# A change to a kernel

A Trainium2 kernel in Tile. Each change is traced through the code before it is run; then its result is given, and at the end why.

## The inputs

From the reference program:

~~~python
D_MODEL = 1024
BATCH = 1
SEQ = 1024
DEPTH = 1
N_BRANCH = 3
A_WIDTH = D_MODEL
A_GROUPS = 4
A_CHUNK = 128
B_HEADS = 8
B_HEAD_DIM = 64
B_WIDTH = B_HEADS * B_HEAD_DIM
Q_BLOCK = 128
C_HEADS = 8
C_HEAD_DIM = 64
C_WIDTH = C_HEADS * C_HEAD_DIM
C_DECAY_LORA = 64
C_AAA_LORA = 64
C_MV_LORA = 32
C_GATE_LORA = 128
C_GN_EPS = 64e-5
D_FF = ((8 * D_MODEL // 3 + 255) // 256) * 256
A_COLS = 2 * A_WIDTH
B_COLS = 3 * B_WIDTH + B_HEADS
C_COLS = 3 * C_WIDTH + C_DECAY_LORA + C_AAA_LORA + C_GATE_LORA
G_COLS = N_BRANCH * D_MODEL
IN_COLS = A_COLS + B_COLS + C_COLS + G_COLS
IN_SPLITS = (A_COLS, A_COLS + B_COLS, A_COLS + B_COLS + C_COLS)
B_SPLITS = (B_WIDTH, 2 * B_WIDTH, 3 * B_WIDTH)
C_SPLITS = (C_WIDTH, 2 * C_WIDTH, 3 * C_WIDTH, 3 * C_WIDTH + C_DECAY_LORA,
            3 * C_WIDTH + C_DECAY_LORA + C_AAA_LORA)
NORM_EPS = 1e-6
LN_EPS = 1e-5
kernel_name = 'hybrid_gated_gmlp_fox_rwkv7'
_first_inputs = setup_inputs
_narrow_inputs = setup_inputs
~~~

The reference program's inputs, by name, type and shape:

~~~text
x: float32 [1, 1024, 1024]
norm_mix: float32 [1, 1024]
w_in: float32 [1, 1024, 8456]
gate_bias: float32 [1, 3, 1024]
a_ln_g: float32 [1, 1024]
a_ln_b: float32 [1, 1024]
a_w_s: float32 [1, 4, 128, 128]
a_b_s: float32 [1, 4, 128]
b_f_bias: float32 [1, 8]
c_mu: float32 [1, 1792]
c_w0: float32 [1, 512]
c_w_up: float32 [1, 64, 512]
c_a0: float32 [1, 512]
c_a_up: float32 [1, 64, 512]
c_g_up: float32 [1, 128, 512]
c_k_k: float32 [1, 512]
c_k_a: float32 [1, 512]
c_r_k: float32 [1, 8, 64]
c_lnx_g: float32 [1, 512]
c_lnx_b: float32 [1, 512]
c_v0: float32 [0, 512]
c_v_down: float32 [0, 512, 32]
c_v_up: float32 [0, 32, 512]
p_a: float32 [1, 1024, 1024]
p_b: float32 [1, 512, 1024]
p_c: float32 [1, 512, 1024]
w_out: float32 [1, 1024, 1024]
norm_ffn: float32 [1, 1024]
w_gate_up: float32 [1, 1024, 5632]
w_down: float32 [1, 2816, 1024]
norm_final: float32 [1024]
~~~

## The kernel

This version passes the check below. Parts that the changes do not touch are left out, as marked.

~~~python
from contextlib import ExitStack
import concourse.bass as bass
import concourse.tile as tile
from concourse import mybir
from concourse.masks import make_identity
from concourse._compat import with_exitstack
F32 = mybir.dt.float32
F32R = mybir.dt.float32r
AF = mybir.ActivationFunctionType
ALU = mybir.AluOpType
PSUM = bass.MemoryType.PSUM
DRAM = bass.MemoryType.DRAM
P = 128
S = 1024
D = 1024
KT = D // P
NT = S // P
HALF = 512
A_COLS, B_COLS, C_COLS = 2048, 1544, 1792
B0 = A_COLS
C0 = A_COLS + B_COLS
G0 = C0 + C_COLS
HD = 64
CH = 64
NC8 = HALF // CH
DFF = 2816
FT = DFF // P
E_HALF = 0.6065306597126334
NORM_EPS = 1e-6
# ... lines 30 to 42 stand in the diff
T_BEGIN, T_FINISH = 25.0, 48.0
PAR_ROWS = [("norm_mix", 8), ("norm_ffn", 8), ("gate_bias", 24), ("c_mu", 14), ("c_w0", 4), ("c_a0", 4),
            ("c_k_k", 4), ("c_k_a", 4), ("c_r_k", 4), ("c_lnx_g", 4), ("c_lnx_b", 4), ("a_ln_g", 8)]
PAR_OFF = {}
_o = 0
for _n, _c in PAR_ROWS:
    PAR_OFF[_n] = _o
    _o += _c
NPAR = _o
def tile_pool(tc, **kw):
    return tc.tile_pool(reuse_waits="tile", **kw)
@with_exitstack
def kernel_body(ctx: ExitStack, tc: tile.TileContext, a: dict, out: bass.AP):
    nc = tc.nc
    x = a["x"][0]
    w_in = a["w_in"][0]
    p_a, p_b, p_c = a["p_a"][0], a["p_b"][0], a["p_c"][0]
    w_out, w_gu, w_dn = a["w_out"][0], a["w_gate_up"][0], a["w_down"][0]
    const = ctx.enter_context(tc.tile_pool(name="const", bufs=1))
    dram = ctx.enter_context(tc.tile_pool(name="dram", bufs=1, space=DRAM))
    ident = const.tile([P, P], F32, name="ident")
    make_identity(nc, ident)
# ... lines 65 to 73 left out
    cq = const.tile([P, NT, 8], F32, name="cq")
    stats = const.tile([P, NT, 4, 6], F32, name="stats")
    wpool = ctx.enter_context(tile_pool(tc, name="w", bufs=1))
    gstack = ctx.enter_context(ExitStack())
    gps = gstack.enter_context(tile_pool(tc, name="gps", bufs=2, space=PSUM))
# ... lines 79 to 81 left out
    lrpool = lrst.enter_context(tile_pool(tc, name="lw", bufs=1))
    hp_stack = ExitStack()
    hpool = hp_stack.enter_context(tile_pool(tc, name="h", bufs=1, side="right"))
# ... lines 85 to 89 left out
    x_in = [{(i, b): fx.tile([P, 2, 256], F32, name="x_in", tag="piece", bufs=22) for b in (0, 2, 1, 3) for i in range(2)} for _ in range(2)]
    def load_x(half, n):
        for (i, b), xt in list(x_in[half].items())[n:n + 4]:
# ... lines 93 to 99 left out
    for q, (n, c) in enumerate(PAR_ROWS):
# ... lines 101 to 105 left out
    nc.tensor.transpose(pps, prow, ident[:NPAR, :NPAR])
    nc.vector.tensor_copy(par, pps)
    omu = const.tile([P, 14], F32, name="omu")
    nc.vector.tensor_scalar(omu, par[:, PAR_OFF["c_mu"]:PAR_OFF["c_mu"] + 14], -1.0, 1.0, op0=ALU.mult, op1=ALU.add)
    oka = const.tile([P, 4], F32, name="oka")
    nc.vector.tensor_scalar(oka, par[:, PAR_OFF["c_k_a"]:PAR_OFF["c_k_a"] + 4], -1.0, 1.0, op0=ALU.mult, op1=ALU.add)
    def w_split(raw, shape):
        hi = wpool.tile([P] + shape, F32R, name="w_hi", tag="w_hi", bufs=2)
        lo = wpool.tile([P] + shape, F32R, name="w_lo", tag="w_lo", bufs=2)
        nc.scalar.copy(hi, raw)
        nc.gpsimd.tensor_tensor(lo, raw, hi.bitcast(F32), ALU.subtract)
        return hi, lo
    def w_cols(w, c, kt=KT):
        raw = wpool.tile([P, kt, P], F32, name="w_raw", tag="w_raw", bufs=2)
        nc.sync.dma_start(raw, w[:, c:c + P].rearrange("(kt p) c -> p kt c", p=P))
        return w_split(raw, [kt, P])
    def w_block(w, c, k0, nk, n=256):
        raw = wpool.tile([P, nk, n], F32, name="w_raw", tag="w_raw", bufs=2)
        nc.sync.dma_start(raw, w[k0 * P:(k0 + nk) * P, c:c + n].rearrange("(kt p) c -> p kt c", p=P))
        return w_split(raw, [nk, n])
    def mm3(ps, lhs, rhs, first, last):
        nc.tensor.matmul(ps, lhs[0], rhs[0], start=first, stop=False)
        nc.tensor.matmul(ps, lhs[0], rhs[1], start=False, stop=False)
        nc.tensor.matmul(ps, lhs[1], rhs[0], start=False, stop=last)
    def gemm_t(ps, wt, act_hi, act_lo, half, kts=KT):
        sl = slice(half * HALF, (half + 1) * HALF)
        hi, lo = wt
        for kt in range(kts):
            mm3(ps, (hi[:, kt, :], lo[:, kt, :]), (act_hi[kt][:, sl], act_lo[kt][:, sl]), kt == 0, kt == kts - 1)
    def gemm_rows(banks, w, c, k0, kts, act_hi, act_lo, t0=0):
        k1 = 0
        while k1 < kts:
            nk = 4 if (kts - k1) % 4 == 0 else (kts - k1 + 1) // 2
            hi, lo = w_block(w, c, k0 + k1, nk)
# ... lines 140 to 146 left out
    def forget_tail(pool, pspool, z):
        u = pool.tile([P, NT, 8], F32, name="zu")
        nc.scalar.activation(u, z, AF.Abs)
        nc.scalar.activation(u, u, AF.Exp, scale=-1.0)
        nc.scalar.activation(u, u, AF.Ln, bias=1.0)
# ... lines 152 to 154 left out
        prev = 0.0
        for half in range(2):
            ps = pspool.tile([P, HALF], F32, name="ps_z", tag="m")
            for t in range(4):
                nc.tensor.transpose(ps[0:8, t * P:(t + 1) * P], z[:, 4 * half + t, :], ident)
            cc = pool.tile([P, HALF], F32, name="cc", tag="gt", bufs=2)[0:8]
            nc.vector.tensor_tensor_scan(cc, one8.to_broadcast([8, HALF]), ps[0:8], prev, op0=ALU.mult, op1=ALU.add)
            prev = cc[:, HALF - 1:HALF]
            nc.sync.dma_start(c_d[:, half * HALF:(half + 1) * HALF], cc)
            ps = pspool.tile([P, 4, 8], F32, name="cq_ps", tag="m")
            for t in range(4):
                nc.tensor.transpose(ps[:, t, :], cc[:, t * P:(t + 1) * P], ident[0:8, 0:8])
            nc.vector.tensor_copy(cq[:, 4 * half:4 * half + 4, :], ps)
# ... lines 168 to 171 left out
    def pieces_of(order):
        count = {}
        for n in order:
            if n in "0123":
                yield from ((k, (int(n),)) for k in "krv")
                continue
            count[n] = count.get(n, -1) + 1
            yield n, count[n]
    def projections(order, pool, stats=None, pspool=None, own=None):
        pieces = list(pieces_of(order)) + [None]
        def row_block(kind, j, k):
            c, n = (B0 + 1280, 264) if kind == "F" else ((D if kind == "v" else B0 + 1024) + 256 * j, 256)
            return w_block(w_in, c, 4 * k, 4, n)
        def is_row(kind, j):
            return kind in "FVv" and not isinstance(j, tuple)
        def fetch(p):
            if p is not None:
                return row_block(*p, 0) if is_row(*p) else w_cols(w_in, column_of(*p))
        nxt = fetch(pieces[0])
        for n, (kind, j) in enumerate(pieces[:-1]):
            w = nxt
            if not is_row(kind, j):
                nxt = fetch(pieces[n + 1])
                carry = None
                for half in range(2):
                    sl = slice(half * HALF, (half + 1) * HALF)
                    ps = gps.tile([P, HALF], F32, name="ps_g", tag="g")
                    for kt in range(KT):
                        mm3(ps, (w[0][:, kt, :], w[1][:, kt, :]), (h_hi[kt][:, sl], h_lo[kt][:, sl]), kt == 0, kt == KT - 1)
                        if kt < KT - 1:
                            yield
                    gt = pool.tile([P, HALF], F32, name="gt", tag="gt", bufs=2)
# ... lines 204 to 207 left out
                    else:
                        if kind == "u":
                            nc.scalar.activation(gt, ps, AF.Gelu_apprx_tanh)
                        else:
                            nc.scalar.copy(gt, ps)
                        dst, r0 = {"q": q_d, "k": k_d, "u": u_d, "g": gate_d}[kind], j * P
                    nc.sync.dma_start(dst[r0:r0 + P, sl], gt)
# ... lines 215 to 218 left out
            if kind == "F":
                fb = pool.tile([P, 1, 8], F32, name="fb")
                nc.gpsimd.dma_start(fb.rearrange("p u h -> p (u h)"), a["b_f_bias"][0].partition_broadcast(P))
                z = pool.tile([P, NT, 8], F32, name="z")
            for t2 in range(NT // 2):
                banks = [gps.tile([P, width], F32, name="ps_r", tag="g") for _ in range(2)]
                for kb in range(2):
                    hi, lo = blocks[kb]
                    for i in range(2):
                        ts = slice((2 * t2 + i) * P, (2 * t2 + i + 1) * P)
                        for kt in range(4):
                            mm3(banks[i], (h_hi[4 * kb + kt][:, ts], h_lo[4 * kb + kt][:, ts]), (hi[:, kt, :], lo[:, kt, :]),
                                kb == 0 and kt == 0, kb == 1 and kt == 3)
                            if kt % 2 and (kb, i, kt) != (1, 1, 3):
                                yield
                    if t2 == 3 and kb == 0:
                        nxt = fetch(pieces[n + 1])
                gt = pool.tile([P, 2, 256], F32, name="gt", tag="gt", bufs=2)
                for i in range(2):
                    t = 2 * t2 + i
                    if kind == "v":
                        nc.scalar.activation(gt[:, i, :], banks[i], AF.Gelu_apprx_tanh)
                        nc.vector.bn_stats(stats[:, t, j, :], gt[:, i, :])
                    else:
                        nc.scalar.copy(gt[:, i, :], banks[i][:, 0:256])
                    if kind == "F":
                        nc.vector.tensor_tensor(z[:, t, :], banks[i][:, 256:264], fb[:, 0, :], ALU.add)
                dst, c = (v_d, 256 * j) if kind == "v" else (vb_d, 256 if kind == "F" else 0)
                nc.sync.dma_start(dst[2 * t2 * P:(2 * t2 + 2) * P, c:c + 256].rearrange("(j p) c -> p j c", p=P), gt)
# ... lines 248 to 259 stand in the diff
    mc_d = dram.tile([D, S], F32, name="mc_d")
    q_d = dram.tile([512, S], F32, name="q_d")
    k_d = dram.tile([512, S], F32, name="k_d")
    vb_d = dram.tile([S, 512], F32, name="vb_d")
    u_d = dram.tile([D, S], F32, name="u_d")
    v_d = dram.tile([S, D], F32, name="v_d")
    gate_d = dram.tile([3 * D, S], F32, name="gate_d")
    class Seven:
        def __init__(self, pool, npiece, ops, w, cols, done, nbuf=2):
            self.pool, self.npiece, self.w, self.cols, self.done, self.nbuf = pool, npiece, w, cols, done, nbuf
            self.B11, self.B21, self.B22, self.T1, self.T2, self.T3, self.T4 = ops
        def piece(self, name, shape=(HALF,), dtype=F32):
            return self.pool.tile([P, *shape], dtype, name=name, tag="piece", bufs=self.npiece)
        def product(self, pool, tag, w, t):
            ps = pool.tile([P, HALF], F32, name="ps_f", tag=tag)
            for k in range(4):
                mm3(ps, (w[0][:, k, :], w[1][:, k, :]), t[k], k == 0, k == 3)
            return ps
        def split(self, dst, src, eng):
            nc.scalar.copy(dst[0], src)
# ... lines 280 to 284 left out
        def fetch(self, f):
            c = self.cols(f)[0]
            g = wpool.tile([P, KT, P], F32, name="w_raw", tag="w_raw", bufs=2)
            nc.sync.dma_start(g, self.w[:, c:c + P].rearrange("(kt p) c -> p kt c", p=P))
            return g, w_split(g, [KT, P])
        def begin(self, f, fetched=None):
            g, A1 = fetched or self.fetch(f)
            u, c11 = (self.pool.tile([P, HALF], F32, name=n, tag=n, bufs=2) for n in ("u", "c11"))
            nc.scalar.copy(u, self.product(gps, "g", [w[:, 0:4] for w in A1], self.B11))
            nc.vector.tensor_tensor(c11, u, self.product(gps, "g", [w[:, 4:8] for w in A1], self.B21), ALU.add)
            return g, u, c11
        def sums(self, f, g, scratch=()):
            c = self.cols(f)[1]
            ups, scratch = [], list(scratch)
            for j in range(2):
                up = scratch.pop() if scratch else self.piece("up_raw", (4, P))
                nc.sync.dma_start(up, self.w[j * HALF:(j + 1) * HALF, c:c + P].rearrange("(kt p) c -> p kt c", p=P))
                ups.append(up)
            A11, A12, A21, A22 = g[:, 0:4], g[:, 4:8], ups[0], ups[1]
            s1, s2 = (scratch.pop() if scratch else self.piece(n, (4, P)) for n in ("s1", "s2"))
# ... lines 305 to 311 left out
            s4 = scratch.pop() if scratch else s2
            nc.vector.tensor_tensor(s4, A12, s2, ALU.subtract)
            yield self.prepared(s4)
        def rest(self, f, begun, ops, fps):
            g, u, c11 = begun
            kept = self.done(f, 0, 0, c11)
# ... lines 318 to 325 left out
            self.done(f, 1, 0, c21, kept)
            nc.vector.tensor_tensor(u, u, self.product(fps, "f", S4, self.B22), ALU.add)
            self.done(f, 1, 1, c22, self.done(f, 0, 1, u))
    class Halves(list):
        def __getitem__(self, ix):
            half = ix[1].start // HALF
            return list.__getitem__(self, half)[:, ix[1].start - half * HALF:ix[1].stop - half * HALF]
    h_part = lambda n, k, half: hpool.tile([P, HALF], F32R, name=f"h_{n}{k}{half}")
    h_hi, h_lo = ([Halves([h_part(n, k, 0), None]) for k in range(KT)] for n in ("hi", "lo"))
    def operand(pool, name):
        return [(pool.tile([P, HALF], F32R, name=f"{name}{k}_hi"), pool.tile([P, HALF], F32R, name=f"{name}{k}_lo")) for k in range(4)]
    hh = lambda k, half: tuple(h[k][:, half * HALF:(half + 1) * HALF] for h in (h_hi, h_lo))
# ... lines 338 to 342 left out
    own_d = dram.tile([12 * P, S], F32, name="own_d")
    kept_col = {}
    def gate_done(f, i, l, c, kept=None):
# ... lines 346 to 351 left out
        nc.scalar.activation(c, c, AF.Sigmoid, bias=pc("gate_bias", j))
        nc.sync.dma_start(gate_d[j * P:(j + 1) * P, l * HALF:(l + 1) * HALF], c)
    gs = Seven(fx, 22, ([hh(k, 0) for k in range(4)], [hh(4 + k, 0) for k in range(4)], B22, T1, T2, T3, T4),
               w_in, lambda f: tuple((G0 + (LATE + 2 * f + i) * P if f < NF else C0 + (EARLY[f - NF] + i) * P) for i in range(2)),
               gate_done, 1)
    lw = [lrpool.tile([P, HALF], F32, name=f"lw{i}") for i in range(2)]
    lg = [lrpool.tile([P, HALF], F32, name=f"lg{i}") for i in range(2)]
# ... lines 359 to 381 left out
    for half in range(2):
# ... lines 383 to 406 left out
        for k in range(4):
            for kt in (k, 4 + k):
# ... lines 409 to 413 left out
                if half == 0:
                    hi, lo = hh(kt, 0)
                    nc.scalar.activation(hi, ps, AF.Copy, scale=pc("norm_mix", kt))
                    nc.vector.scalar_tensor_tensor(lo, ps, pc("norm_mix", kt), hi.bitcast(F32), op0=ALU.mult, op1=ALU.subtract)
                    nc.gpsimd.tensor_tensor(b, hi.bitcast(F32), lo.bitcast(F32), ALU.add)
                else:
                    nc.scalar.activation(b, ps, AF.Copy, scale=pc("norm_mix", kt))
# ... lines 421 to 426 left out
        if half == 0:
            begun = [gs.begin(0, fetched[0])]
            first = [next(ops0)]
    begun.append(gs.begin(1, fetched[1]))
# ... lines 431 to 435 left out
    first += [next(ops0) for _ in range(2)]
    for k in range(4):
        gs.split(T4[k], b21[k], nc.vector)
    first += list(ops0)
    for k in range(4):
        B22.append([h22_tile(2 * k + i, F32R) for i in range(2)])
        gs.split(B22[k], b22[k], nc.vector)
        h_hi[4 + k].__setitem__(1, B22[k][0])
        h_lo[4 + k].__setitem__(1, B22[k][1])
    xst.close()
    with ExitStack() as st:
        fps = st.enter_context(tile_pool(tc, name="g_ps", bufs=6, space=PSUM))
        for f in range(NF + len(EARLY)):
            if 1 < f + 1 < NF + len(EARLY):
                begun.append(gs.begin(f + 1))
# ... lines 451 to 453 left out
            else:
                gs.rest(f, begun[f], list(gs.sums(f, begun[f][0])), fps)
        wts = [w_cols(w_in, C0 + ci * P) for ci in (12, 13)]
        for k in range(4):
# ... lines 458 to 462 left out
            h_hi[k].__setitem__(1, T2[k][0])
            h_lo[k].__setitem__(1, T2[k][1])
        low_rank(0, wts)
    gstage.close()
    sg_d, av_d, gl_d = (dram.tile([512, S], F32, name=n) for n in ("sg_d", "av_d", "gl_d"))
    with ExitStack() as st:
        lr = st.enter_context(tile_pool(tc, name="lr", bufs=1))
        lps = st.enter_context(tile_pool(tc, name="lr_ps", bufs=6, space=PSUM))
        def parts(name, raw, eng):
            hi, lo = (lr.tile([P, HALF], F32R, name=name + n) for n in ("_hi", "_lo"))
            nc.scalar.copy(hi, raw)
# ... lines 474 to 481 left out
        for half in range(2):
            nc.scalar.activation(lw[half][0:64, :], lw[half][0:64, :], AF.Tanh)
            nc.scalar.activation(lg[half], lg[half], AF.Sigmoid)
            lw_p, lg_p = parts(f"lw{half}", lw[half], nc.vector), parts(f"lg{half}", lg[half], nc.vector)
            ts = slice(half * HALF, (half + 1) * HALF)
            for hp in range(4):
                cs = slice(hp * P, (hp + 1) * P)
                ps_w, ps_a, ps_g = (lps.tile([P, HALF], F32, name=n, tag="l") for n in ("ps_w", "ps_a", "ps_gt"))
                for n, (i, j) in enumerate(((0, 0), (0, 1), (1, 0))):
                    for ps, rs in ((ps_w, slice(0, 64)), (ps_a, slice(64, 128))):
                        nc.tensor.matmul(ps, wa_p[i][rs, cs], lw_p[j][rs, :], start=n == 0, stop=n == 2)
                mm3(ps_g, [p[:, cs] for p in g_p], lg_p, True, True)
                for ps, bias, dst in ((ps_w, "c_w0", sg_d), (ps_a, "c_a0", av_d), (ps_g, None, gl_d)):
                    t = lr.tile([P, HALF], F32, name="lr_out", tag="lr_out", bufs=6)
                    if bias:
                        nc.scalar.activation(t, ps, AF.Sigmoid, bias=pc(bias, hp))
                    else:
                        nc.vector.tensor_copy(t, ps)
                    nc.sync.dma_start(dst[cs, ts], t)
    lrst.close()
    rwkv_branch(tc, a, locals())
    lora.close()
    def y_split(yd, yp, own=False):
        for k in range(4):
            raw = (yp if own else wpool).tile([P, S], F32, name="y_raw", tag="y_raw" if own else "w_raw", bufs=4 if own else 2)
            nc.scalar.dma_start(raw, yd[k * P:(k + 1) * P, :])
            hi = yp.tile([P, S], F32R, name="y_hi", tag="y_hi", bufs=4)
            lo = yp.tile([P, S], F32R, name="y_lo", tag="y_lo", bufs=4)
# ... lines 510 to 516 stand in the diff
        if br * KT + j < LATE:
            nc.scalar.activation(gt, gt, AF.Sigmoid, bias=pc("gate_bias", br * KT + j))
# ... lines 519 to 531 stand in the diff
    def prepare_a(sb, pool):
        ws = pool.tile([P, 4, P], F32, name="ws", tag="gt", bufs=2)
        nc.gpsimd.dma_start(ws, a["a_w_s"][0].rearrange("g t s -> t g s"))
        ps = gps.tile([P, 4, P], F32, name="ps_w", tag="g")
        for g in range(4):
            nc.tensor.transpose(ps[:, g, :], ws[:, g, :], ident)
        wsT = sb.tile([P, 4, P], F32, name="wsT")
        nc.vector.tensor_copy(wsT, ps)
        nc.gpsimd.affine_select(wsT, wsT, pattern=[[0, 4], [1, P]], compare_op=ALU.is_ge, fill=0.0, base=0, channel_multiplier=-1)
        one = sb.tile([P, 1], F32, name="one")
        nc.vector.memset(one, 1.0)
        l2 = pool.tile([2, D], F32, name="l2", tag="gt", bufs=2)
        nc.vector.memset(l2, 1.0)
        nc.gpsimd.dma_start(l2[0:1, :], a["a_ln_b"])
        r2 = pool.tile([2, 4 * P], F32, name="r2", tag="gt", bufs=2)
        nc.gpsimd.dma_start(r2[1:2, :], a["a_b_s"].rearrange("l g t -> l (g t)"))
        ps = gps.tile([P, HALF], F32, name="ps_r", tag="g")
        nc.tensor.matmul(ps[0:1, :], one, wsT.rearrange("s g t -> s (g t)"), start=True, stop=True)
        nc.vector.tensor_copy(r2[0:1, :], ps[0:1, :])
        R = sb.tile([P, 8, P], F32, name="R")
        for q in range(2):
            ps = gps.tile([P, 4, P], F32, name="ps_R", tag="g")
            for j in range(4):
                c = 4 * q + j
                nc.tensor.matmul(ps[:, j, :], l2[:, c * P:(c + 1) * P], r2[:, (c // 2) * P:(c // 2 + 1) * P], start=True, stop=True)
            nc.vector.tensor_copy(R[:, 4 * q:4 * q + 4, :], ps)
        mv = sb.tile([P, NT, 2], F32, name="mv")
        for t in range(NT):
            nc.vector.bn_aggr(mv[:, t, :], stats[:, t])
        rs = sb.tile([P, NT], F32, name="rs")
        nc.scalar.activation(rs, mv[:, :, 1], AF.Sqrt, bias=eps_l)
# ... lines 563 to 581 stand in the diff
        sb = st.enter_context(tile_pool(tc, name="a_sb", bufs=1))
# ... lines 583 to 591 stand in the diff
        yas = []
        gp = yast.enter_context(tile_pool(tc, name="a_keep", bufs=1, side="right"))
        for c in range(8):
            v = sb.tile([P, NT, P], F32, name="v", tag="v", bufs=2)
            nc.scalar.dma_start(v, v_d[:, c * P:(c + 1) * P].rearrange("(t p) c -> p t c", p=P))
            for t in range(NT):
                nc.vector.tensor_scalar(v[:, t, :], v[:, t, :], mv[:, t, 0:1], rs[:, t:t + 1], op0=ALU.subtract, op1=ALU.mult)
            hi = gp.tile([P, S], F32R, name="ya_hi", tag="ya_hi", bufs=8)
            lo = gp.tile([P, S], F32R, name="ya_lo", tag="ya_lo", bufs=8)
            for half in range(2):
                sl = slice(half * HALF, (half + 1) * HALF)
                u = sb.tile([P, 4, P], F32, name="u", tag="u", bufs=3)
                uf = u.rearrange("p n t -> p (n t)")
                nc.scalar.dma_start(uf, u_d[c * P:(c + 1) * P, sl])
# ... lines 606 to 608 left out
                mx = sb.tile([P, 4, P], F32, name="mx", tag="mx", bufs=2)
                nc.vector.scalar_tensor_tensor(mx, ps, pc("a_ln_g", c), R[:, c:c + 1, :].to_broadcast([P, 4, P]),
                                               op0=ALU.mult, op1=ALU.add)
                nc.vector.tensor_tensor(u, u, mx, ALU.mult)
                nc.scalar.copy(hi[:, sl], uf)
                nc.gpsimd.tensor_tensor(lo[:, sl], uf, hi[:, sl].bitcast(F32), ALU.subtract)
            yas.append((hi, lo))
            nc.sync.dma_start(macc[c], mc_d[c * P:(c + 1) * P, :])
            project(1, p_b, c, yb, pp, macc[c])
    mpool = mstack.enter_context(tile_pool(tc, name="m", bufs=1))
    m_hi = [mpool.tile([P, S], F32R, name=f"m_hi{k}") for k in range(KT)]
    m_lo = [mpool.tile([P, S], F32R, name=f"m_lo{k}") for k in range(KT)]
    for j in range(KT):
        project(0, p_a, j, yas, pp, macc[j], (m_hi[j], m_lo[j]))
    yast.close()
    pst.close()
    mixst.close()
    x1_d = dram.tile([S, D], F32, name="x1_d")
    act_d = {n: dram.tile([FT // 2 * P, HALF], F32, name=f"act_{n}") for n in ("A11", "A12", "A22", "S1", "S2", "S3", "S4")}
    tstack = ExitStack()
    h2pool = tstack.enter_context(tile_pool(tc, name="h2", bufs=1, side="right"))
    B11, B21 = operand(h2pool, "B11"), operand(h2pool, "B21")
    fx = tstack.enter_context(tile_pool(tc, name="fx", bufs=1, side="right"))
    x1_piece = lambda name, shape=(HALF,): fx.tile([P, *shape], F32, name=name, tag="piece", bufs=25)
    blocks = {}
    def act_done(f, i, l, c, kept=None):
# ... lines 635 to 637 left out
        nc.gpsimd.tensor_tensor(c, c, kept, ALU.mult)
# ... lines 639 to 658 left out
    with ExitStack() as st:
        xp = st.enter_context(tile_pool(tc, name="n2", bufs=1, side="right"))
        ops = st.enter_context(tile_pool(tc, name="wo_ps", bufs=4, space=PSUM))
        xps = st.enter_context(tile_pool(tc, name="n2_ps", bufs=2, space=PSUM))
        bf = [None] * KT
        for half in range(2):
# ... lines 665 to 668 left out
            for b in range(4):
                for i in range(2):
                    nc.scalar.dma_start(x1[i][b], rows_of(x, i, b))
                banks = [ops.tile([P, 2, 256], F32, name="ps_o", tag="o") for _ in range(2)]
                gemm_rows(banks, w_out, 256 * b, 0, KT, m_hi, m_lo, 4 * half)
                for i in range(2):
# ... lines 675 to 677 left out
                    for j in range(2):
                        junk = xp.tile([P, 256], F32, name="junk", tag="junk", bufs=1)
                        nc.scalar.activation(junk, xt[:, j], AF.Square, accum_out=sq[:, 2 * i + j, b:b + 1])
            if half == 1:
# ... lines 682 to 684 left out
                first = [next(ops0) for _ in range(2)]
# ... lines 686 to 737 left out
    with ExitStack() as st:
        sb = st.enter_context(tile_pool(tc, name="d_sb", bufs=1))
# ... lines 740 to 756 left out
                    B[j, l, i] = wpool.tile([P, 2, HALF], F32, name="w_raw", tag="w_raw", bufs=2)[:, 0:n]
# ... lines 758 to 774 left out
        def add(i, l, t, ps, fresh=False):
# ... lines 776 to 796 left out
        def product(name, b, done, nl=0, between=None):
# ... lines 798 to 824 left out
        def done(t, ps):
            us.append(sb.tile([P, HALF], F32, name=f"u{t}"))
# ... lines 827 to 838 left out
        def done(t, ps):
# ... lines 840 to 843 left out
        def done(t, ps):
# ... lines 845 to 848 left out
        def done(t, ps):
# ... lines 850 to 854 left out
        def done(t, ps):
# ... lines 856 to 863 left out
def rwkv_branch(tc, a, e):
    nc = tc.nc
    const, dram, ident, pc, par = e["const"], e["dram"], e["ident"], e["pc"], e["par"]
    oka, projections, stats, sg_d, av_d, gl_d, own_d = (e[k] for k in ("oka", "projections", "stats", "sg_d", "av_d", "gl_d", "own_d"))
    eps_g, yc_d = e["eps_g"], e["yc_d"]
    with ExitStack() as st:
        cp = st.enter_context(tile_pool(tc, name="c_const", bufs=1))
        ch = st.enter_context(tile_pool(tc, name="c_chain", bufs=1))
        sb = st.enter_context(tile_pool(tc, name="c_sb", bufs=1))
# ... lines 873 to 889 left out
        for r in range(2):
            rs = slice(64 * r, 64 * r + 64)
            nc.gpsimd.affine_select(mask[rs, 0:64], mask[rs, 0:64], pattern=[[1, 64]], compare_op=ALU.is_ge, fill=0.0,
                                    base=-1, channel_multiplier=-1)
            nc.gpsimd.affine_select(mask[rs, 64:128], mask[rs, 64:128], pattern=[[1, 64]], compare_op=ALU.is_ge, fill=0.0,
                                    base=0, channel_multiplier=-1)
        idn4 = ch.tile([4, 8, 32], F32, name="idn4", tag="XT", bufs=1)
        nc.vector.memset(idn4, 0.0)
        nc.gpsimd.affine_select(idn4, idn4, pattern=[[-4, 8], [1, 32]], compare_op=ALU.not_equal, fill=1.0,
                                base=0, channel_multiplier=-1)
        sel = ch.tile([4, 32, 4], F32, name="sel", tag="tmp", bufs=1)
        nc.vector.memset(sel, 0.0)
        nc.gpsimd.affine_select(sel, sel, pattern=[[0, 32], [1, 4]], compare_op=ALU.not_equal, fill=1.0,
                                base=0, channel_multiplier=-1)
        ps = mps.tile([P, HALF], F32, name="ps_i", tag="m")
# ... lines 905 to 909 left out
        def t2(name, dtype=F32):
            return sb.tile([P, HALF], dtype, name=name, tag="c2", bufs=14)
        rest = projections(ORDER, ch, stats, mps, own_d)
        done = [0]
        def fill(n):
            for _ in range(n):
                if next(rest, 0) != 0:
                    done[0] += 1
        v3 = lambda t_: t_.rearrange("p (c t) -> p c t", t=CH)
        QT = HALF // 2
# ... lines 920 to 922 left out
        def begin(n, u):
            hp, ts = 2 * (n // 4), slice(n % 4 * QT, (n % 4 + 1) * QT)
# ... lines 925 to 959 left out
            kb = sb.tile([P, NC8, 2, CH], F32, name="kb", tag="kb", bufs=1)
# ... lines 961 to 973 left out
        def finish(n, u):
            hp, ts = 2 * (n // 4), slice(n % 4 * QT, (n % 4 + 1) * QT)
            kb, kr, pd, r, v = (u[m] for m in ("kb", "kr", "pd", "r", "v"))
# ... lines 977 to 1087 left out
        def chain(n, u):
            hp, ts = 2 * (n // 4), slice(n % 4 * QT, (n % 4 + 1) * QT)
# ... lines 1090 to 1102 left out
            for c in range(NQ):
# ... lines 1104 to 1113 left out
                for e_ in range(2):
                    for h, hs in enumerate(heads):
                        nc.tensor.matmul(up[heads[1 - h], e_, :], A[hs, NQ * e_ + c, 1 - h, 0:64], zs[hs, e_, :], start=True, stop=True)
                nc.vector.tensor_copy(VU[64:128, c::NQ, heads[0]], up[64:128])
                nc.scalar.copy(VU[0:64, c::NQ, heads[1]], up[0:64])
# ... lines 1119 to 1128 left out
                for e_ in range(2):
                    nc.vector.scalar_tensor_tensor(nxt[:, e_, :], old[:, e_, :], pd[:, NQ * e_ + c, CH - 1:CH], sp[:, e_, :],
                                                   op0=ALU.mult, op1=ALU.add)
                for e_ in range(2):
                    for h, hs in enumerate(heads):
# ... lines 1134 to 1138 left out
            nc.scalar.copy(hl[0], yv)
# ... lines 1140 to 1152 left out
            nc.scalar.activation(sq, ps, AF.Ln, bias=eps_g, scale=1.0 / HD)
            nc.scalar.activation(sq, sq, AF.Exp, scale=-0.5)
            nc.vector.tensor_tensor(y, y, sq, ALU.mult)
            yield
            for e_, es in both:
                nc.vector.scalar_tensor_tensor(y[:, es], y[:, es], pc("c_lnx_g", hp + e_), bon[:, es], op0=ALU.mult, op1=ALU.add)
                nc.vector.scalar_tensor_tensor(y[:, es], y[:, es], pc("c_lnx_b", hp + e_), gl[:, es], op0=ALU.add, op1=ALU.mult)
            nc.gpsimd.dma_start(rows2(yc_d, hp, ts), two(y))
        class Steps:
            def __init__(self, gen, total, start, end):
                self.gen, self.total, self.start, self.end, self.t = gen, total, start, end, 0.0
            def until(self, x):
                while self.t < (x - self.start) / (self.end - self.start) * self.total:
                    t = next(self.gen, None)
# ... lines 1167 to 1169 left out
            def rest(self):
                for _ in self.gen:
                    pass
        units = [{} for _ in range(8)]
        total, lead = 448, (24, 48)
        first = Steps(begin(0, units[0]), T_BEGIN, 0.0, 1.0)
        for p in range(lead[0]):
            first.until((p + 1) / lead[0])
            fill(1)
        first.rest()
        last = iter(())
        for n in range(-1, 8):
            streams = []
            if n < 7:
                streams.append(Steps(finish(n + 1, units[n + 1]), T_FINISH, 0.0, 0.93))
            if n < 6:
                streams.append(Steps(begin(n + 2, units[n + 2]), T_BEGIN, 0.35, 1.0))
            body = chain(n, units[n]) if n >= 0 else None
            left = total - sum(lead)
            share = left * (n + 1) // 8 - left * n // 8 if body else lead[1]
            slot = 0
            for p in range(share):
                while body and slot * share <= p * SLOTS and slot < SLOTS:
                    next(body)
                    next(last, None)
                    slot += 1
                for s in streams:
                    s.until((p + 1) / share)
                fill(1)
            for s in streams:
                s.rest()
            if body:
                last = body
                next(body)
        for _ in last:
            pass
        for _ in rest:
            pass
# ... lines 1208 to 1217 stand in the diff
        lps = st.enter_context(tile_pool(tc, name="b_lps", bufs=1, space=PSUM))
        top, bot = slice(0, 64), slice(64, 128)
        def project(hp):
            sp = sb if hp % 2 else sbe
            QS = [sp.tile([P, S], F32R, name=f"QS{h}", tag=f"QS{h}") for h in range(2)]
            K1 = [sp.tile([P, S], F32R, name=f"K1{h}", tag=f"K1{h}") for h in range(2)]
            Kh = sp.tile([P, S], F32R, name="Kh", tag="Kh")
            Ql = sbe.tile([P, S], F32R, name="Ql", tag="Ql")
            raw = sb.tile([P, S], F32, name="qk_raw", tag="qk_raw", bufs=1)
            nc.sync.dma_start(raw, q_d[hp * P:(hp + 1) * P, :])
            for h, rs in ((0, top), (1, bot)):
                nc.scalar.activation(QS[h][rs, :], raw[rs], AF.Copy, scale=0.125)
                nc.vector.scalar_tensor_tensor(Ql[rs, :], raw[rs], 0.125, QS[h][rs, :].bitcast(F32), op0=ALU.mult, op1=ALU.subtract)
            nc.gpsimd.dma_start(QS[0][bot], Ql[top])
            nc.gpsimd.dma_start(QS[1][top], Ql[bot])
            raw = sb.tile([P, S], F32, name="qk_raw", tag="qk_raw", bufs=1)
            nc.sync.dma_start(raw, k_d[hp * P:(hp + 1) * P, :])
            nc.scalar.copy(Kh, raw)
            for h, rs in ((0, top), (1, bot)):
                nc.vector.tensor_tensor(K1[h][rs, :], raw[rs], Kh[rs, :].bitcast(F32), ALU.subtract)
            nc.gpsimd.dma_start(K1[0][bot], Kh[top])
            nc.gpsimd.dma_start(K1[1][top], Kh[bot])
            return QS, K1, Kh
        qk = [project(0)]
        qk.append(project(1))
        V = [sb.tile([P, NT, 256], F32, name=f"V{i}") for i in range(2)]
# ... lines 1244 to 1309 stand in the diff
    import concourse.bacc as _bacc
    import concourse.tile as _tile
    from concourse import mybir as _mybir
    from concourse.bass_utils import run_bass_kernel_spmd as _run
    nc = _bacc.Bacc("TRN2", target_bir_lowering=False, num_devices=1)
    arrays, args = {}, {}
    for name, val in inputs.items():
        v = _np.ascontiguousarray(val)
        if v.size == 0:
            continue
        arrays[f"in_{name}_dram"] = v
        args[name] = nc.dram_tensor(f"in_{name}_dram", v.shape, _mybir.dt.from_np(v.dtype), kind="ExternalInput").ap()
    shape, dtype = _OUTS[0]
    out = nc.dram_tensor("out_0_dram", shape, _mybir.dt.from_np(_np.dtype(dtype)), kind="ExternalOutput").ap()
    with _tile.TileContext(nc) as tc:
        kernel_body(tc, args, out)
    r = _run(nc, [arrays], core_ids=[0])
    return r.results[0]["out_0_dram"]
~~~

## The check

Each version is built for the chip and then run in the instruction-level simulator with its race detector on. The run must end, and the outputs must be finite and agree with the reference within bounds. A version can fail by a data race, a semaphore race, a deadlock, NaN or inf, wrong values, a read of memory that it has not written, or a refusal by the build. The simulator fills memory that was never written with NaN and refuses most reads of bytes that still belong to an earlier tile. Tile gives a tile its slot at its first write; tiles of one tag take their slots in the order in which the code first writes them, while other ready work may be reordered; a deadlock over slots is found when the kernel is built. The race detector takes semaphore waits and drains, with what follows from them, as order. Queue order serves between TensorE's matmuls and transposes, except in the row-tile case below; on another engine it does not order a compute instruction's write after an earlier compute instruction's read, whatever the distance. It also counts as data races, when nothing orders them, two engines on one PSUM bank and 32-partition quadrant, reads included; two matmuls from different row tiles of one tiling mode into one bank and quadrant; and two Pool instructions in which different Q7 cores both read or both write the same 16 partitions, the cores being counted from each operand's start partition. A wait on an engine's compute instruction covers its earlier compute instructions. Most reads of SBUF or PSUM bytes last written under another tensor's name are refused, padding included.

## Change 1, to the kernel above

~~~diff
--- before.py
+++ after.py
@@ -30,13 +30,11 @@
 LN_EPS = 1e-5
 GN_EPS = 64e-5
 NEG = -3.0e38
-AHEAD_B = {(0, 0): 1, (0, 2): 1, (1, 0): 1, (1, 2): 1}
-PREP = (3, 2)
+PREP = (3, 4)
 YB = 2
 NL = 3
 BT = 2
 LATE = 2
-MERGE_B = {(2, 0): 5, (2, 2): 1, (3, 0): 1, (3, 2): 1}
 ORDER = "k2k3kkVFqqqquuuuuuuugg"
 LATER = "vvvv"
 SLOTS = 12
@@ -248,12 +246,6 @@
                 yield
             if kind == "F":
                 forget_tail(pool, pspool, z)
-    later = []
-    def ahead(n, pool):
-        if n and not later:
-            later.append(projections(LATER, pool, stats))
-        for _ in range(n * 32):
-            next(later[0])
     yb_d = dram.tile([512, S], F32, name="yb_d")
     yc_d = dram.tile([512, S], F32, name="yc_d")
     c_d = dram.tile([8, S], F32, name="c_d")
@@ -510,7 +502,10 @@
             nc.scalar.copy(hi, raw)
             nc.gpsimd.tensor_tensor(lo, raw, hi.bitcast(F32), ALU.subtract)
             yield hi, lo
-    def project(br, pw, j, ys, pool, acc=None, m=None):
+    def project(*args, **kw):
+        for _ in project_steps(*args, **kw):
+            pass
+    def project_steps(br, pw, j, ys, pool, acc=None, m=None):
         wt = w_cols(pw, j * P, len(ys))
         gt = pool.tile([P, S], F32, name="gt", tag="gt", bufs=2)
         nc.scalar.dma_start(gt, gate_d[br * D + j * P:br * D + (j + 1) * P, :])
@@ -519,13 +514,18 @@
         for half in range(2):
             sl = slice(half * HALF, (half + 1) * HALF)
             ps = gps.tile([P, HALF], F32, name="ps_p", tag="g")
-            gemm_t(ps, wt, [y[0] for y in ys], [y[1] for y in ys], half, len(ys))
+            for kt, y in enumerate(ys):
+                mm3(ps, (wt[0][:, kt, :], wt[1][:, kt, :]), (y[0][:, sl], y[1][:, sl]), kt == 0, kt == len(ys) - 1)
+                if kt < len(ys) - 1:
+                    yield
             nc.vector.tensor_tensor(gt[:, sl], gt[:, sl], ps, ALU.mult)
             if acc is not None:
                 nc.vector.tensor_tensor(acc[:, sl], acc[:, sl], gt[:, sl], ALU.add)
             if m is not None:
                 nc.scalar.copy(m[0][:, sl], acc[:, sl])
                 nc.vector.tensor_tensor(m[1][:, sl], acc[:, sl], m[0][:, sl].bitcast(F32), ALU.subtract)
+            if half == 0:
+                yield
         if acc is None:
             nc.sync.dma_start(mc_d[j * P:(j + 1) * P, :], gt)
     mix = {}
@@ -563,19 +563,19 @@
         nc.vector.reciprocal(rs, rs)
         mix.update(wsT=wsT, R=R, mv=mv, rs=rs)
     mixst, ycst, yc = ExitStack(), ExitStack(), []
-    def merge_c(n):
-        if n and not yc:
-            hp_stack.close()
-            mixp = mixst.enter_context(tile_pool(tc, name="mix", bufs=1, side="right"))
-            ycp = ycst.enter_context(tile_pool(tc, name="yc", bufs=1, side="right"))
-            mix.update(pools=(mixp, ycp))
-            yc.extend([ycp, y_split(yc_d, ycp), [], 0])
-        for _ in range(n):
-            if len(yc[2]) < 4:
-                yc[2].append(next(yc[1]))
-            else:
-                project(2, p_c, yc[3], yc[2], yc[0])
-                yc[3] += 1
+    def open_c():
+        hp_stack.close()
+        mixp = mixst.enter_context(tile_pool(tc, name="mix", bufs=1, side="right"))
+        ycp = ycst.enter_context(tile_pool(tc, name="yc", bufs=1, side="right"))
+        mix.update(pools=(mixp, ycp))
+        yc.extend([ycp, list(y_split(yc_d, ycp)), 0])
+    def beside_attention(pool):
+        yield from projections(LATER, pool, stats)
+        open_c()
+        while yc[2] < KT - YB:
+            yc[2] += 1
+            yield from project_steps(2, p_c, yc[2] - 1, yc[1], yc[0])
+            yield
     attention_branch(tc, a, locals())
     mstack, pst, yast = ExitStack(), ExitStack(), ExitStack()
     with ExitStack() as st:
@@ -583,9 +583,9 @@
         yp = st.enter_context(tile_pool(tc, name="y", bufs=1))
         mps = st.enter_context(tile_pool(tc, name="a_mps", bufs=4, space=PSUM))
         wsT, R, mv, rs = (mix[n] for n in ("wsT", "R", "mv", "rs"))
-        merge_c(max(KT - yc[3] - YB, 0))
         yb = list(y_split(yb_d, yp, own=True))
-        merge_c(KT - yc[3])
+        for j in range(yc[2], KT):
+            project(2, p_c, j, yc[1], yc[0])
         ycst.close()
         pp = pst.enter_context(tile_pool(tc, name="p_acc", bufs=1, side="right"))
         macc = [pp.tile([P, S], F32, name=f"macc{j}") for j in range(KT)]
@@ -1208,10 +1208,8 @@
 def attention_branch(tc, a, e):
     nc = tc.nc
     dram, ident = e["dram"], e["ident"]
-    h_hi, h_lo, w_in, w_cols, gemm_t, gemm_rows, mm3, gps, ahead = (
-        e[k] for k in ("h_hi", "h_lo", "w_in", "w_cols", "gemm_t", "gemm_rows", "mm3", "gps", "ahead"))
-    yb_d, q_d, k_d, vb_d, c_d, cq, stats, merge_c, mix, prepare_a = (
-        e[k] for k in ("yb_d", "q_d", "k_d", "vb_d", "c_d", "cq", "stats", "merge_c", "mix", "prepare_a"))
+    yb_d, q_d, k_d, vb_d, c_d, cq, beside_attention, mix, prepare_a = (
+        e[k] for k in ("yb_d", "q_d", "k_d", "vb_d", "c_d", "cq", "beside_attention", "mix", "prepare_a"))
     with ExitStack() as st:
         sbe = st.enter_context(tile_pool(tc, name="b_even", bufs=1))
         sb = st.enter_context(tile_pool(tc, name="b_sb", bufs=1))
@@ -1244,66 +1242,102 @@
         def load_v(b):
             nc.scalar.dma_start(V[b], vb_d[:, 256 * b:256 * b + 256].rearrange("(t p) c -> p t c", p=P))
         load_v(0)
-        for hp in range(4):
+        dense = beside_attention(sb)
+        def fill(n):
+            for _ in range(n):
+                next(dense, None)
+        steps = [(hp, qb) for hp in range(4) for qb in range(NT)]
+        weight = [4 + qb for _, qb in steps]
+        DENSE = 4 * 32 + (KT - YB) * 8
+        ck, PTs = {}, {}
+        def logits(hp, qb):
             QS, K1, Kh = qk[hp]
-            if hp == 2:
-                load_v(1)
-            if 0 < hp < 3:
-                qk.append(project(hp + 1))
-            ck = []
+            nk = (qb + 1) * P
+            qs = slice(qb * P, (qb + 1) * P)
+            lps_ = [lps.tile([P, S], F32, name="lp", tag="lp", bufs=2) for _ in range(2)]
             for h in range(2):
-                t_ = sb.tile([P, S], F32, name="ck", tag="ck", bufs=2)
-                nc.sync.dma_start(t_, c_d[2 * hp + h:2 * hp + h + 1, :].partition_broadcast(P))
-                ck.append(t_)
-            for grp in range(4):
-                ahead(AHEAD_B.get((hp, grp), 0), sb)
-                merge_c(MERGE_B.get((hp, grp), 0))
-                if (hp, grp) == PREP:
-                    prepare_a(*mix["pools"])
-                nkb = 2 * grp + 2
-                PT = [[sb.tile([P, 4, 256], F32, name="PT", tag="PT", bufs=4) for _ in range((nkb + 3) // 4)] for h in range(2)]
-                for qi in range(2):
-                    qb = 2 * grp + qi
-                    nk = (qb + 1) * P
-                    qs = slice(qb * P, (qb + 1) * P)
-                    lps_ = [lps.tile([P, S], F32, name="lp", tag="lp", bufs=2) for _ in range(2)]
-                    for h in range(2):
-                        for c0 in range(0, nk, HALF):
-                            c1 = min(c0 + HALF, nk)
-                            nc.tensor.matmul(lps_[h][:, c0:c1], QS[h][:, qs], K1[h][:, c0:c1], start=True, stop=False)
-                    for c0 in range(0, nk, HALF):
-                        c1 = min(c0 + HALF, nk)
-                        for h, rs in ((0, top), (1, bot)):
-                            nc.tensor.matmul(lps_[h][:, c0:c1], QS[h][rs, qs], Kh[rs, c0:c1], start=False, stop=True)
-                    for h in range(2):
-                        lp = lps_[h]
-                        lg = sb.tile([P, S], F32, name="lg", tag="lg", bufs=3)
-                        hd = 2 * hp + h
-                        nc.gpsimd.tensor_scalar(lg[:, 0:nk], ck[h][:, 0:nk], -1.0, cq[:, qb, hd:hd + 1], op0=ALU.mult, op1=ALU.add)
-                        nc.gpsimd.affine_select(lg[:, qs], lg[:, qs], pattern=[[-1, P]], compare_op=ALU.is_ge, fill=NEG,
-                                                base=0, channel_multiplier=1)
-                        mx = sb.tile([P, 1], F32, name="mx", tag="mx", bufs=4)
-                        nc.vector.tensor_tensor_reduce(lg[:, 0:nk], lp[:, 0:nk], lg[:, 0:nk], 1.0, NEG, ALU.add, ALU.max, mx)
-                        nc.vector.tensor_scalar(mx, mx, -1.0, None, op0=ALU.mult)
-                        sm = sb.tile([P, 1], F32, name="sm", tag="sm", bufs=4)
-                        nc.scalar.activation(lg[:, 0:nk], lg[:, 0:nk], AF.Exp, bias=mx, accum_out=sm)
-                        nc.vector.reciprocal(sm, sm)
-                        nc.vector.tensor_scalar(lg[:, 0:nk], lg[:, 0:nk], sm, None, op0=ALU.mult)
-                        for k0 in range(0, qb + 1, 4):
-                            n = min(4, qb + 1 - k0)
-                            tp = lps.tile([P, 4, P], F32, name="tp", tag="t", bufs=1)
-                            for j in range(n):
-                                nc.tensor.transpose(tp[:, j, :], lg[:, (k0 + j) * P:(k0 + j + 1) * P], ident)
-                            nc.scalar.copy(PT[h][k0 // 4][:, 0:n, qi * P:(qi + 1) * P], tp[:, 0:n, :])
-                op = lps.tile([P, 256], F32, name="op", tag="o", bufs=1)
-                for kb in range(nkb):
-                    q0 = P if kb == nkb - 1 else 0
-                    for h in range(2):
-                        nc.tensor.matmul(op[64 * h:64 * h + 64, q0:256], V[hp // 2][:, kb, (hp % 2) * P + 64 * h:(hp % 2) * P + 64 * h + 64],
-                                         PT[h][kb // 4][:, kb % 4, q0:256], start=kb == 0, stop=kb == nkb - 1)
-                ob = sb.tile([P, 256], F32, name="ob", tag="ob", bufs=2)
-                nc.vector.tensor_copy(ob, op)
-                nc.sync.dma_start(yb_d[hp * P:(hp + 1) * P, grp * 256:(grp + 1) * 256], ob)
+                for c0 in range(0, nk, HALF):
+                    c1 = min(c0 + HALF, nk)
+                    nc.tensor.matmul(lps_[h][:, c0:c1], QS[h][:, qs], K1[h][:, c0:c1], start=True, stop=False)
+            for c0 in range(0, nk, HALF):
+                c1 = min(c0 + HALF, nk)
+                for h, rs in ((0, top), (1, bot)):
+                    nc.tensor.matmul(lps_[h][:, c0:c1], QS[h][rs, qs], Kh[rs, c0:c1], start=False, stop=True)
+            rows = []
+            for h in range(2):
+                lg = sb.tile([P, S], F32, name="lg", tag="lg", bufs=4)
+                hd = 2 * hp + h
+                nc.gpsimd.tensor_scalar(lg[:, 0:nk], ck[hp][h][:, 0:nk], -1.0, cq[:, qb, hd:hd + 1], op0=ALU.mult, op1=ALU.add)
+                nc.gpsimd.affine_select(lg[:, qs], lg[:, qs], pattern=[[-1, P]], compare_op=ALU.is_ge, fill=NEG,
+                                        base=0, channel_multiplier=1)
+                rows.append(lg)
+            return hp, qb, lps_, rows
+        def softmax(hp, qb, lps_, rows):
+            nk = (qb + 1) * P
+            for h in range(2):
+                lp, lg = lps_[h], rows[h]
+                mx = sb.tile([P, 1], F32, name="mx", tag="mx", bufs=4)
+                nc.vector.tensor_tensor_reduce(lg[:, 0:nk], lp[:, 0:nk], lg[:, 0:nk], 1.0, NEG, ALU.add, ALU.max, mx)
+                nc.vector.tensor_scalar(mx, mx, -1.0, None, op0=ALU.mult)
+                sm = sb.tile([P, 1], F32, name="sm", tag="sm", bufs=4)
+                nc.scalar.activation(lg[:, 0:nk], lg[:, 0:nk], AF.Exp, bias=mx, accum_out=sm)
+                nc.vector.reciprocal(sm, sm)
+                nc.vector.tensor_scalar(lg[:, 0:nk], lg[:, 0:nk], sm, None, op0=ALU.mult)
+        def transposes(hp, qb, lps_, rows):
+            grp, qi = qb // 2, qb % 2
+            if qi == 0:
+                PTs[hp, grp] = [[sb.tile([P, 4, 256], F32, name="PT", tag="PT", bufs=4) for _ in range((2 * grp + 5) // 4)] for h in range(2)]
+            for h in range(2):
+                for k0 in range(0, qb + 1, 4):
+                    n = min(4, qb + 1 - k0)
+                    tp = lps.tile([P, 4, P], F32, name="tp", tag="t", bufs=1)
+                    for j in range(n):
+                        nc.tensor.transpose(tp[:, j, :], rows[h][:, (k0 + j) * P:(k0 + j + 1) * P], ident)
+                    nc.scalar.copy(PTs[hp, grp][h][k0 // 4][:, 0:n, qi * P:(qi + 1) * P], tp[:, 0:n, :])
+        def values(hp, grp):
+            PT = PTs.pop((hp, grp))
+            nkb = 2 * grp + 2
+            op = lps.tile([P, 256], F32, name="op", tag="o", bufs=1)
+            for kb in range(nkb):
+                q0 = P if kb == nkb - 1 else 0
+                for h in range(2):
+                    nc.tensor.matmul(op[64 * h:64 * h + 64, q0:256], V[hp // 2][:, kb, (hp % 2) * P + 64 * h:(hp % 2) * P + 64 * h + 64],
+                                     PT[h][kb // 4][:, kb % 4, q0:256], start=kb == 0, stop=kb == nkb - 1)
+            ob = sb.tile([P, 256], F32, name="ob", tag="ob", bufs=2)
+            nc.vector.tensor_copy(ob, op)
+            nc.sync.dma_start(yb_d[hp * P:(hp + 1) * P, grp * 256:(grp + 1) * 256], ob)
+        prev, done = None, 0
+        for i, (hp, qb) in enumerate(steps):
+            if qb == 0:
+                if hp == 2:
+                    load_v(1)
+                if 0 < hp < 3:
+                    qk.append(project(hp + 1))
+                ck[hp] = []
+                for h in range(2):
+                    t_ = sb.tile([P, S], F32, name="ck", tag="ck", bufs=2)
+                    nc.sync.dma_start(t_, c_d[2 * hp + h:2 * hp + h + 1, :].partition_broadcast(P))
+                    ck[hp].append(t_)
+            if (hp, qb) == PREP:
+                prepare_a(*mix["pools"])
+            cur = logits(hp, qb)
+            softmax(*cur)
+            target = DENSE * sum(weight[:i + 1]) // sum(weight)
+            part = (target - done) * 2 // 3
+            fill(part)
+            if prev:
+                transposes(*prev)
+                if prev[1] % 2:
+                    fill((target - done - part) // 2)
+                    part += (target - done - part) // 2
+                    values(prev[0], prev[1] // 2)
+            fill(target - done - part)
+            done = target
+            prev = cur
+        transposes(*prev)
+        values(prev[0], prev[1] // 2)
+        for _ in dense:
+            pass
 _OUTS = [((1, 1024, 1024), "float32")]
 def kernel(**inputs):
     import numpy as _np
~~~

### Trace

1. The diff in order.
   - Constants: `PREP` goes from (3, 2) to (3, 4); `AHEAD_B` and `MERGE_B` go.
   - `ahead` is removed.
   - `project` becomes a wrapper over the generator `project_steps`, which yields between contraction steps and after half 0. It touches `gt` (tag "gt", bufs 2) and `ps_p` (`gps`, tag "g", bufs 2).
   - `merge_c` is replaced by `open_c` and `beside_attention`.
   - The caller after attention projects the remaining `j` from `yc[2]`.
   - `attention_branch` unpacks fewer names.
   - The attention loop becomes `logits`, `softmax`, `transposes` (one step late) and `values`, with `fill` between. `lg` goes from 3 to 4 buffers; `lp`, `tp`, `op`, `PT` and `ck` keep theirs.

2. PSUM. `lp` is [128, 1024] fp32, 4 KiB, so two tiles take 4 banks. `tp` and `op` take one each and `gps` takes two: 8 of 8, as before.

3. The `lg` pipeline. Step i writes 2 `lg` in `logits(hp, qb)` before `transposes(*prev)` reads the previous 2. That makes 4 live with `bufs=4`. At step i+1 the new pair needs the slots of step i-1, whose transposes were issued in step i. This closes. `lg` grows by 4 KiB per partition; the space total cannot be formed, because several pools' tiles are left out.

4. `lp`. `softmax(*cur)` reads both tiles in the same step, so the next step's `logits` can take them. `PT`: a group with `grp` 3 has (6+5)//4 = 2 tiles per head, 4 in all. The next group's tiles are created in `transposes` at `qi == 0`, after `values` of the previous group was issued at its odd step. Four slots suffice.

5. `ck` and `qk`. At hp=1, qb=0, `project(2)` overwrites the `sbe` tiles of head pair 0. All logits of pair 0 have been issued by then, since only transposes and values lag, and they read `lg`, `PT` and `V`. `V[0]` is not overwritten by `load_v(1)`. `ck[hp]` is read only by `logits`. No stale read appears here.

6. Yields of the dense stream. A "v" piece has 4 trips of `t2`. In each, `if kt % 2 and (kb, i, kt) != (1, 1, 3): yield` gives 2·2·2 − 1 = 7, and the final `yield` at the loop's indent makes 8. So a piece has 32 and four have 128, which agrees with `4 * 32` in `DENSE`. `project_steps` with 4 `ys` yields 3 in half 0, then one at `if half == 0: yield`, then 3 in half 1. With the extra `yield` in `beside_attention` that is 8 per `j`. Six `j` (KT − YB) give 48, so `DENSE` = 176.

7. Where the stream stands when `prepare_a` is called. `weight` is 4..11 per head pair, sum 60, total 240. At the top of the iteration for (3, 4), `done` is the target of step 27: the sum of the first 28 weights is 180 + 4+5+6+7 = 202. The target is 176·202 // 240 = 35552 // 240 = 148. The three `fill` calls of a step add up to `target - done`, so exactly 148 calls of `next` have been made.

8. Are `stats` and `mix["pools"]` ready? Call 129 leaves the projections, runs `open_c` and enters `j` = 0. With 148 calls made, both are set and all `bn_stats` have been issued. Question closed by `yield from projections(LATER, pool, stats)` followed by `open_c()`.

9. Where inside a `project_steps` does call 148 stop? `j` = 0 uses calls 129 to 136, `j` = 1 uses 137 to 144, and `j` = 2 uses 145 to 148. Three are contraction yields; the fourth is the one after half 0. So `gt` of `j` = 2 is loaded, and half 0 of it is multiplied. Still to be issued are `nc.vector.tensor_tensor(gt[:, sl], gt[:, sl], ps, ALU.mult)` for half 1 and the store `nc.sync.dma_start(mc_d[...], gt)`. That `gt` keeps its slot until the store. No `ps_p` is open at this point.

10. Does `prepare_a` share that tag? `mix.update(pools=(mixp, ycp))` and `prepare_a(*mix["pools"])` make its `pool` equal to `ycp`. `project_steps(2, p_c, yc[2] - 1, yc[1], yc[0])` also has `pool` = `yc[0]` = `ycp`. Both use `tag="gt", bufs=2`. `prepare_a` makes `ws`, then `l2`, then `r2` on that tag.

11. Slots by hand. Slot A holds `gt` of `j` = 2. The other, B, held `gt` of `j` = 1, whose store was issued. `ws` takes B and leaves after its four transposes. `l2` takes B at its memset. `r2` is first written by `nc.gpsimd.dma_start(r2[1:2, :], ...)` and needs a third slot: A is held by `gt`, and B by `l2`. `l2` is read by `nc.tensor.matmul(ps[:, j, :], l2[:, ...], r2[:, ...])`, which needs `r2`. So B cannot free before `r2` has a slot, and `r2` must wait for `gt`.

12. Could the scheduler finish `gt` first by moving half 1 of `j` = 2 ahead? Half 1 writes a new `ps_p` on `gps` tag "g". In code order the tag's tiles are `ps_w`, `ps_r`, `ps_R` (q=0), `ps_R` (q=1), then that `ps_p`. Tiles of one tag are first written in code order. `ps_R` is first written by the matmul that reads `r2`, so `ps_p` cannot be written before `r2` exists. The cycle is `r2` → release of `gt` → half 1's `ps_p` → `ps_R` → `r2`. Reordering other ready work does not break it.

13. Why the earlier version had none: `merge_c` ran each `project(2, ...)` to its store, so no `gt` was open at `prepare_a`, and `l2` and `r2` had both slots. The yields removed that property.

14. Remaining places. `w_hi` and `w_lo` are not used by `prepare_a`. The row phase holds both `gps` banks across yields, but no other user of "g" runs before call 129. The tail `for j in range(yc[2], KT)` does 6 and 7 after `for _ in dense: pass`; the count is right.

15. Weighing. The slot cycle of steps 9 to 12 follows from fixed counts, so it holds on every schedule, and it is found when the kernel is built, before any simulation. A refusal for space from `lg` cannot be excluded, but no printed line shows it. The forecast is a deadlock over the "gt" slots of `ycp`, with the order of tag "g" closing the loop.

Verdict before the run: it deadlocks (chance of passing: 5 in 100).

### Result

The version deadlocked.

~~~text
DeadlockException: Deadlock detected!
Tile u_11782 (needed by I-11783, InstDMACopy from kernel.py::605) is waiting for a slot of tag 'u' (without tag= or offset=, a tile's tag is its name) of pool 'a_sb' (bufs=3); all of that tag's slots are held by u_11695, u_11707, u_11770.
Tile w_hi_11346 (needed by I-11348, InstTensorCopy from kernel.py::113) is waiting for a slot of tag 'w_hi' (without tag= or offset=, a tile's tag is its name) of pool 'w' (bufs=2); all of that tag's slots are held by w_hi_11067, w_hi_11207.
Tile w_raw_11594 (needed by I-11595, InstDMACopy from kernel.py::118) is waiting for a slot of tag 'w_raw' (without tag= or offset=, a tile's tag is its name) of pool 'w' (bufs=2); all of that tag's slots are held by w_raw_11344, w_raw_11451.
Tile r2_11114 (needed by I-11115, InstDMACopy from kernel.py::547) is waiting for a slot of tag 'gt' of pool 'yc' (bufs=2); all of that tag's slots are held by gt_11071, l2_11111.
Tile ps_m_11847 (needed by I-11848, InstMatmult from kernel.py::608) is waiting for a slot of tag 'm' of pool 'a_mps' (bufs=4); all of that tag's slots are held by ps_m_11697, ps_m_11709, ps_m_11772, ps_m_11784.
Tile v_11983 (needed by I-11984, InstDMACopy from kernel.py::596) is waiting for a slot of tag 'v' (without tag= or offset=, a tile's tag is its name) of pool 'a_sb' (bufs=2); all of that tag's slots are held by v_11833, v_11908.
If the tiles on a line above must be live at the same time, raise bufs= for their tag or give some of them another tag.
  line 1358, in kernel: with _tile.TileContext(nc) as tc:
~~~

## Trying a fix

Steps 9 to 12 found this. The message shows `r2_11114` waiting on tag 'gt' of pool 'yc', held by `gt_11071` and `l2_11111`. A repair must finish the open `project_steps` before `prepare_a`, needing neither space nor another slot.

~~~diff
--- before.py
+++ after.py
@@ -1320,4 +1320,7 @@
                     ck[hp].append(t_)
             if (hp, qb) == PREP:
+                while done % 8:
+                    fill(1)
+                    done += 1
                 prepare_a(*mix["pools"])
             cur = logits(hp, qb)
~~~

The loop raises `done` from 148 to 152, the yield after `j` = 2 has issued its store. All `gt` slots can then free before `ws`, `l2` and `r2`. The step's target is 154, so two calls remain and the count stays consistent. A race or a further deadlock in left-out lines could have been hidden by the first fault; the printed slot orders show none, which makes a pass likely. Chance of passing: 87 in 100.

The patched version passed the check.

The run confirms that 152 calls leave no `gt` open and that `bufs=4` for `lg` fits; the patched version was not run on a chip. It cures the fault and gives up the spreading of four calls before `logits(3, 4)`. "A repair must finish the open `project_steps`" is false: a third `gt` slot or another tag for `r2` would also break the cycle. The test `done % 8` relies on the 128 calls before `j` = 0, a multiple of 8, and on the 8 calls that each `j` takes.

## Why change 1 failed

The deciding rule, that tiles of one tag are first written in code order, is stated with the check. It puts half 1's `ps_p` behind both `ps_R`, so `gt` cannot finish first.

On a chip. The build stops while the instructions are being ordered, so no program exists and nothing reaches a chip.

The trace in hindsight. The forecast was right, and by the real cause. Steps 9 to 12 decided it, and their count holds: 128 + 8 + 8 + 4 = 148.

Step 7 is false in "The three `fill` calls of a step": the middle call stands under `if prev[1] % 2:`, so steps with an even `prev[1]` make two. Their sum is still `target - done`.

The count of 128 in step 6 crosses left-out lines at the start of the row path; the removed `range(n * 32)` and `DENSE` agree with it. The message settles which tiles hold "gt". Space for the fourth `lg` buffer, left open in steps 3 and 15, is settled by the patched version, which keeps it and passed.

To carry over. When a function that ran to its end becomes a generator that yields with a tile open, count where it stands at each other call that uses the same pool and tag. Then check whether the code that would free that tile must itself wait for the code that needs the slot, through its data or through the order of first writes on any tag.
